# A change to a kernel

A Trainium2 kernel in raw Bass. Each change is traced through the code before it is run; then its result is given, and at the end why.

## The inputs

From the reference program:

~~~python
D_MODEL = 1024
BATCH = 1
SEQ = 512
DEPTH = 1
HEAD_DIM = 128
GDN_HEADS = 4
GDN_QK = GDN_HEADS * HEAD_DIM
GDN_V = GDN_HEADS * HEAD_DIM
GDN_CONV = 4
GDN_CHUNK = 64
NSA_HEADS = 4
NSA_KV_GROUPS = 1
NSA_HPG = NSA_HEADS // NSA_KV_GROUPS
NSA_Q = NSA_HEADS * HEAD_DIM
NSA_KV = NSA_KV_GROUPS * HEAD_DIM
CMP_LEN = 32
CMP_STRIDE = 16
SLC_BLOCK = 64
SLC_TOPK = 16
WINDOW = 512
NSA_Q_BLOCK = 64
FORCE_SCORE = 1.0e4
MEM_LEN = 256
XA_HEADS = 4
XA_HEAD_DIM = D_MODEL // XA_HEADS
D_FF = ((8 * D_MODEL // 3 + 255) // 256) * 256
ROPE_THETA = 10000.0
LN_EPS = 1e-5
RMS_EPS = 1e-6
NEG = -1.0e30
ATTN_SCALE = HEAD_DIM ** -0.5
DN_ALPHA = (2 * DEPTH) ** 0.25
DN_BETA = (8 * DEPTH) ** -0.25
IN_SPLITS = (3 * GDN_QK, GDN_V, GDN_HEADS, GDN_HEADS, NSA_Q, 6 * NSA_KV, 3 * NSA_HEADS, D_MODEL, D_MODEL)
N_IN = sum(IN_SPLITS)
kernel_name = "hybrid_gdn_nsa_deepnorm_block"
~~~

The reference program's inputs, by name, type and shape:

~~~text
x: float32 [1, 512, 1024]
mem: float32 [1, 256, 1024]
positions: int32 [1, 512]
w_in: float32 [1, 1024, 5396]
gdn_conv_w: float32 [1, 4, 1536]
gdn_a_log: float32 [1, 4]
gdn_dt_bias: float32 [1, 4]
gdn_norm_w: float32 [1, 128]
cmp_pos_k: float32 [1, 32, 128]
cmp_pos_v: float32 [1, 32, 128]
cmp_k_w1: float32 [1, 4096, 128]
cmp_k_w2: float32 [1, 128, 128]
cmp_v_w1: float32 [1, 4096, 128]
cmp_v_w2: float32 [1, 128, 128]
w_up_gdn: float32 [1, 512, 1024]
w_up_nsa: float32 [1, 512, 1024]
w_mix_out: float32 [1, 1024, 1024]
ln1_g: float32 [1, 1024]
ln1_b: float32 [1, 1024]
xa_wq: float32 [1, 1024, 1024]
xa_wk: float32 [1, 1024, 1024]
xa_wv: float32 [1, 1024, 1024]
xa_wo: float32 [1, 1024, 1024]
ln2_g: float32 [1, 1024]
ln2_b: float32 [1, 1024]
ffn_w_gate: float32 [1, 1024, 2816]
ffn_w_up: float32 [1, 1024, 2816]
ffn_w_down: float32 [1, 2816, 1024]
ln3_g: float32 [1, 1024]
ln3_b: float32 [1, 1024]
~~~

## The kernel

This version passes the check below. Parts that the changes do not touch are left out, as marked.

~~~python
from contextlib import ExitStack
import concourse.bass as bass
from concourse import mybir
F32 = mybir.dt.float32
F32R = mybir.dt.float32r
I32 = mybir.dt.int32
ALU = mybir.AluOpType
ACT = mybir.ActivationFunctionType
AX_X = mybir.AxisListType.X
P = 128
NEG = -1.0e30
LN_EPS, RMS_EPS = 1e-5, 1e-6
GDN_CONV = 4
CMP_LEN, CMP_STRIDE = 32, 16
C_LEVEL, C_IDENT, C_UPPER, C_ONES, C_CAUSAL, C_CMPADD, C_CMPVALID, C_COLS = 0, 7, 8, 9, 10, 11, 12, 13
TWO_PI = 6.283185307179586
PI_1, PI_2 = 6.28125, 0.0019350051879882812
PI_3 = TWO_PI - PI_1 - PI_2
ROUND = 12582912.0
PI_SAFE = 3.1415925
class Chunk:
    def __init__(self, first, i=0, stride=0):
        self.first, self.i, self.stride = first, i, stride
    def plus(self, k):
        return Chunk(self.first + k, self.i, self.stride)
    @property
    def slot(self):
        return self.first % 2
    def count(self, extra=0):
        return self.first + extra + self.stride * self.i if self.stride else self.first + extra
    def used(self, extra=0):
        return self.count(extra + 1)
    def slot_loads(self):
        n = 16 * (self.first // 2 + 1)
        return n + 16 * (self.stride // 2) * self.i if self.stride else n
class Chain:
    def __init__(self, eng, sem):
        self.eng, self.sem, self.base, self.n = eng, sem, 0, 0
    def do(self, ins):
        self.n += 1
        ins.then_inc(self.sem, 1)
    def wait(self):
        self.eng.wait_ge(self.sem, self.base + self.n)
    def link(self, ins):
        self.do(ins)
        self.wait()
    def loop(self, i, steps):
        self.start, self.steps = self.base + self.n, steps
        self.base, self.n = self.start + i * steps, 0
    def end_loop(self, times):
        assert self.n == self.steps, (self.n, self.steps)
        self.base, self.n = self.start + times * self.steps, 0
def build(nc, x, mem, positions, w_in, gdn_conv_w, gdn_a_log, gdn_dt_bias, gdn_norm_w, cmp_pos_k, cmp_pos_v,
          cmp_k_w1, cmp_k_w2, cmp_v_w1, cmp_v_w2, w_up_gdn, w_up_nsa, w_mix_out, ln1_g, ln1_b,
          xa_wq, xa_wk, xa_wv, xa_wo, ln2_g, ln2_b, ffn_w_gate, ffn_w_up, ffn_w_down, ln3_g, ln3_b, table, out):
    S, D = x.shape[1], x.shape[2]
    ML = mem.shape[1]
    KD = D // P
    R = S // P
    MR = ML // P
    H = gdn_a_log.shape[1]
    HD = gdn_norm_w.shape[1]
    assert HD == P and S == 512 and H == 4 and R == 4
    FF = ffn_w_gate.shape[2]
    KF = FF // P
    N_CMP = S // CMP_STRIDE - CMP_LEN // CMP_STRIDE + 1
    ALPHA = 2.0 ** 0.25
    XH = 4
    XD = D // XH
    COL_A = 3 * H * HD + H * HD
    COL_QN = COL_A + 2 * H
    COL_GN = COL_QN + H * HD + 6 * HD
    COL_GATE = COL_GN + 3 * H
    CH_CONV, CH_Z, CH_NSA, CH_CMP, CH_COMB, CH_MIX = 0, 6, 8, 13, 17, 29
    CH_XK, CH_XV, CH_XQ, CH_XO, CH_FF, CH_DOWN, CH_END = 33, 37, 41, 45, 49, 71, 82
    TR_CONV, TR_Z, TR_NSA, TR_COMB, TR_MIX = 0, 6, 8, 13, 33
    TR_XK, TR_XV, TR_XQ, TR_XO, TR_FF, TR_DOWN = 39, 43, 45, 49, 55, 77
    ctx = ExitStack()
    with ctx:
        def sem(name):
            return ctx.enter_context(nc.semaphore(name))
        KB = 1024
        base = 16512
        def sb(name, shape, dt, at):
            return nc.alloc_sbuf_tensor_at(name, shape, dt, offset=base + at)
        o = [0]
        def fixed(name, shape, dt=F32):
            n = 4
            for s in shape[1:]:
                n *= s
            t = sb(name, shape, dt, o[0])
            o[0] += (n + 31) // 32 * 32
            return t
# ... lines 94 to 104 left out
        RB = (o[0] + 31) // 32 * 32
        def reg(name, shape, at_kb, dt=F32):
            return sb(name, shape, dt, RB + int(at_kb * KB))
# ... lines 108 to 175 left out
        def sm(a, n):
            return small[:, a:a + n]
# ... lines 178 to 195 left out
        banks_all = ctx.enter_context(nc.psum_tensor("banks", [P, 8, 512], F32))
        pb = [banks_all[:, n, :] for n in range(8)]
        w_loaded = [sem("w_loaded0"), sem("w_loaded1")]
        w_hi, w_lo, w_used, tile_ready = sem("w_hi"), sem("w_lo"), sem("w_used"), sem("tile_ready")
# ... lines 200 to 203 left out
        abg_loaded, pos_loaded, par_loaded = sem("abg_loaded"), sem("pos_loaded"), sem("par_loaded")
        def act_split(act, n):
            if n.first >= CH_END:
                return
            act.wait_ge(w_loaded[n.slot], n.slot_loads())
            if n.first >= 2 or n.stride:
                act.wait_ge(w_used, n.used(-1))
            act.activation(whi[:, n.slot], wraw[:, n.slot], ACT.Copy).then_inc(w_hi, 1)
        def act_skip(act, chunks):
            act.sem_inc(w_hi, chunks)
        def pool_skip(pool, n):
            pool.wait_ge(w_used, n.used(1))
            pool.sem_inc(w_lo, 1)
        def lo_split(eng, n):
            eng.wait_ge(w_hi, n.count(1))
            eng.tensor_tensor(wlo[:, n.slot], wraw[:, n.slot], whi[:, n.slot].bitcast(F32),
                              ALU.subtract).then_inc(w_lo, 1)
        def dve_lo_split(dve, n):
            dve.wait_ge(w_lo, n.count())
            lo_split(dve, n)
        def load_chunk(sp, n, src, k, cols):
            if n.first >= 2 or n.stride:
                sp.wait_ge(w_lo, n.count(-1))
                if n.stride:
                    sp.sem_inc(loads_issued, 1)
            sp.dma_start(wraw[:, n.slot, 0:k * cols].rearrange("p (k c) -> p k c", k=k), src)\
              .then_inc(w_loaded[n.slot], 16)
        def rows(w):
            return w[0].rearrange("(k p) c -> p k c", p=P)
        def passes(ps, wt, xt, first, last):
            nc.tensor.matmul(ps, wt[1], xt[0], start=first, stop=False)
            nc.tensor.matmul(ps, wt[0], xt[1], start=False, stop=False)
            return nc.tensor.matmul(ps, wt[0], xt[0], start=False, stop=last)
        def pe_chunk_T(pe, n, act_h, act_l, kt, tiles, banks, n_tok, wait_bank):
            cols = tiles * P
            wh = whi[:, n.slot, 0:kt * cols].rearrange("p (k c) -> p k c", k=kt)
            wl = wlo[:, n.slot, 0:kt * cols].rearrange("p (k c) -> p k c", k=kt)
            pe.wait_ge(w_lo, n.count(1))
            for m in range(tiles):
                wait_bank(m)
                for k in range(kt):
                    c = slice(m * P, (m + 1) * P)
                    last = passes(pb[banks[m]][:, 0:n_tok], (wh[:, k, c], wl[:, k, c]),
                                  (act_h[:, k, :], act_l[:, k, :]), k == 0, k == kt - 1)
                last.then_inc(w_used if m == tiles - 1 else tile_ready, 1)
# ... lines 249 to 264 left out
        STAGGERED = ((0, 0), (0, 1), (1, 0), (0, 2), (1, 1), (0, 3), (1, 2), (1, 3))
        def pe_chunk_pair(pe, n, act_h, act_l, k0, kt, banks, first, between=None):
            for s, r in STAGGERED:
                m = n.plus(s)
                if r == 0:
                    pe.wait_ge(w_lo, m.count(1))
# ... lines 271 to 286 left out
        def pe_turn(pe, key, src, nr, steps=range(KD), bank0=4):
            ps_ready, hi_done, lo_done = turn[key]
            g = R // nr
            for s in steps:
                if s >= 4:
                    pe.wait_ge(lo_done, s - 3)
                for k in range(g * s, g * s + g):
                    for r in range(nr):
                        c = (k % g * nr + r) * P
                        last = nc.tensor.transpose(pb[bank0 + s % 4][:, c:c + P], src[:, r, k * P:(k + 1) * P], ident)
                last.then_inc(ps_ready, 1)
        def turned(s, nt, bank0):
            return pb[bank0 + s % 4].rearrange("p (k t) -> p k t", t=nt)
        def act_turn(act, key, dst, nt, steps=range(KD), bank0=4):
            ps_ready, hi_done, lo_done = turn[key]
            g = S // nt
            for s in steps:
                act.wait_ge(ps_ready, s + 1)
                act.activation(dst[:, g * s:g * s + g, :], turned(s, nt, bank0), ACT.Copy).then_inc(hi_done, 1)
        def dve_turn(dve, key, hi, dst, nt, steps=range(KD), bank0=4):
            ps_ready, hi_done, lo_done = turn[key]
            g = S // nt
            for s in steps:
                dve.wait_ge(hi_done, s + 1)
                k = slice(g * s, g * s + g)
                dve.tensor_tensor(dst[:, k, :], turned(s, nt, bank0), hi[:, k, :].bitcast(F32), ALU.subtract)\
                   .then_inc(lo_done, 1)
        def pe_turn_row(pe, key, src, r, wait_half=lambda a: None):
            for a in range(2):
                wait_half(a)
                for k in range(4):
                    c = (4 * a + k) * P
                    last = nc.tensor.transpose(pb[4 * (1 - a) + r][:, k * P:(k + 1) * P], src[:, r, c:c + P], ident)
                last.then_inc(turn[key][0], 1)
        def turned_row(a, r):
            return pb[4 * (1 - a) + r].rearrange("p (k t) -> p k t", t=P)
        def act_turn_row(act, key, dst, r):
            for a in range(2):
                act.wait_ge(turn[key][0], 2 * r + a + 1)
                act.activation(dst[:, 4 * a:4 * a + 4, r * P:(r + 1) * P], turned_row(a, r), ACT.Copy).then_inc(turn[key][1], 1)
        def dve_turn_row(dve, key, hi, dst, r):
            for a in range(2):
                dve.wait_ge(turn[key][1], 2 * r + a + 1)
                v = (slice(None), slice(4 * a, 4 * a + 4), slice(r * P, (r + 1) * P))
                dve.tensor_tensor(dst[v], turned_row(a, r), hi[v].bitcast(F32), ALU.subtract).then_inc(turn[key][2], 1)
# ... lines 332 to 368 left out
        class Attention:
            ORDER = (0, 1, 3, 2)
            def tile(self, s):
                return self.ORDER[s % R]
            def __init__(self, name, groups, parts, width, key_tiles, scale, probs, probs_T, st):
                self.parts = parts
                self.n, self.width, self.key_tiles, self.scale = groups * R, width, key_tiles, scale
                self.probs, self.probs_T, self.st = probs, probs_T, st.rearrange("p k (s b) -> p k s b", b=2)
                self.s_ps, self.nmax, self.exp, self.scaled, self.t_ps, self.t_done, self.used = (
                    sem(f"{name}_{k}") for k in ("s_ps", "nmax", "exp", "scaled", "t_ps", "t_done", "used"))
        nsa = Attention("nsa", H, 1, lambda t: (t + 1) * P, lambda t: t + 1, HD ** -0.5, pnat, pT, stats[:, :, :])
        xat = Attention("xat", XH // 2, 4, lambda t: ML, lambda t: MR, XD ** -0.5, pxnat, pxT, xstats[:, :, :])
        def pe_attention(pe, at, scores, values, between=None, lag=2):
            for s in range(at.n + lag + 4):
                if between:
                    between(s)
                if s < at.n:
                    if s >= 2:
                        pe.wait_ge(at.exp, s - 1)
                    for b in range(2):
                        last = scores(s // R, b, at.tile(s), pb[4 + 2 * (s % 2) + b])
                    last.then_inc(at.s_ps, 1)
                t = s - lag
                if 0 <= t < at.n:
# ... lines 393 to 395 left out
                    for b in range(2):
                        for k in range(at.key_tiles(at.tile(t))):
# ... lines 398 to 405 left out
        def act_attention(act, at, finish):
            for s in range(at.n + 6):
                if s < at.n:
# ... lines 409 to 411 left out
                    w = at.width(at.tile(s))
# ... lines 413 to 418 left out
                if 0 <= t < at.n:
                    act.wait_ge(at.t_ps, t + 1)
                    g, q = t // R, at.tile(t)
# ... lines 422 to 431 left out
        def dve_attention(dve, ch, at, factor, finish):
            for s in range(at.n + 7):
                if s < at.n:
                    w = at.width(at.tile(s))
# ... lines 436 to 440 left out
                if 0 <= t < at.n:
                    w = at.width(at.tile(t))
                    dve.wait_ge(at.exp, t + 1)
                    ch.link(dve.reciprocal(at.st[:, 2, t, :], at.st[:, 1, t, :]))
                    f = factor(t // R, at.tile(t))
# ... lines 446 to 459 left out
        def _(sp):
# ... lines 461 to 466 left out
            def at(start, n):
                return bass.ds(start, n)
            def loads(n0, steps, src, k, cols):
                if steps // 2 > 1:
                    with sp.Fori(0, steps // 2) as i:
                        for j in range(2):
                            load_chunk(sp, Chunk(n0 + j, i, 2), src(i, j), k, cols)
                    rest = range(steps // 2 * 2, steps)
                else:
                    rest = range(steps)
                for s in rest:
                    load_chunk(sp, Chunk(n0 + s), src(s // 2, s % 2), k, cols)
            nv = GDN_CONV * 3 * H
            sp.dma_start(vec[0:nv, :], gdn_conv_w[0].rearrange("i (t c) -> (i t) c", c=P)).then_inc(vec_loaded, 16)
# ... lines 481 to 491 left out
            sp.wait_ge(abg_zero, 1)
            sp.dma_start(abg_raw[:, :, 0:8], win[:, :, COL_A:COL_A + 8]).then_inc(abg_loaded, 16)
            sp.dma_start(abg_raw[:, :, 8:20], win[:, :, COL_GN:COL_GN + 12]).then_inc(abg_loaded, 16)
            loads(2, 6, lambda i, j: win[:, :, at(512 + i * 512 + j * 256, 256)], KD, 256)
            loads(CH_NSA, 5, lambda i, j: win[:, :, at(COL_QN + i * 512 + j * 256, 256)], KD, 256)
            for s in range(4):
                w1 = (cmp_k_w1, cmp_v_w1)[s // 2][0].rearrange("(l d) c -> d l c", d=P)
                load_chunk(sp, Chunk(CH_CMP + s), w1[:, 16 * (s % 2):16 * (s % 2) + 16, :], 16, P)
            upa, upb = rows(w_up_gdn), rows(w_up_nsa)
            with sp.Fori(0, 2) as i:
                c = Chunk(CH_COMB, i, 6)
                for g, (col, up) in enumerate(((COL_GATE + D, upb), (COL_GATE, upa))):
                    for j in range(2):
                        load_chunk(sp, c.plus(3 * g + j), win[:, :, at(col + i * 512 + j * 256, 256)], KD, 256)
                    load_chunk(sp, c.plus(3 * g + 2), up[:, :, at(i * 512, 512)], H, 512)
            sp.wait_ge(nsa.used, H)
            sp.dma_start(xnat[:, :, :], x_rows).then_inc(xn_loaded, 16)
            sp.wait_ge(oa_done, H)
            sp.dma_start(memnat[:, :, :], mem.rearrange("a (r p) d -> p (a r) d", p=P)).then_inc(mem_loaded, 16)
            def nat(w):
                w = rows(w)
                return lambda i, j: w[:, 4 * j:4 * j + 4, at(i * 512, 512)]
            def chan(w):
                w = rows(w)
                return lambda i, j: w[:, :, at(i * 512 + j * 256, 256)]
            loads(CH_MIX, 4, nat(w_mix_out), 4, 512)
            loads(CH_XK, 4, chan(xa_wk), KD, 256)
            loads(CH_XV, 4, nat(xa_wv), 4, 512)
            loads(CH_XQ, 4, chan(xa_wq), KD, 256)
            loads(CH_XO, 4, nat(xa_wo), 4, 512)
            wg, wu = rows(ffn_w_gate), rows(ffn_w_up)
            loads(CH_FF, 22, lambda i, j: (wg, wu)[j][:, :, at(i * 256, 256)], KD, 256)
            wd = rows(ffn_w_down)
            for s in range(11):
                load_chunk(sp, Chunk(CH_DOWN + s), wd[:, 2 * s:2 * s + 2, :], 2, 1024)
            for r in range(R - 1):
                sp.wait_ge(ln3_rows, r + 1)
                sp.dma_start(out_rows[:, r, :], xnat[:, r, :]).then_inc(out_stored, 16)
            for i in range(2):
                c = slice(i * D // 2, (i + 1) * D // 2)
                sp.wait_ge(ln_done[3], i + 1)
                sp.dma_start(out_rows[:, R - 1, c], xnat[:, R - 1, c]).then_inc(out_stored, 16)
            sp.wait_ge(out_stored, 16 * (R + 1))
        @block.gpsimd
        def _(pool):
            with pool.Fori(0, CH_CMP // 2) as i:
                for j in range(2):
                    lo_split(pool, Chunk(j, i, 2))
            lo_split(pool, Chunk(CH_CMP - 1))
            for s in range(4):
                pool_skip(pool, Chunk(CH_CMP + s))
            lo_split(pool, Chunk(CH_COMB))
            for h in range(H):
                pool.wait_ge(dexp_done, h + 1)
                pool.affine_select(out=decay[:, h, :], in_=decay[:, h, :], compare_op=ALU.is_ge, fill=0.0,
                                   base=0, pattern=[[0, R], [1, P]], channel_multiplier=-1).then_inc(dmask_done, 1)
            for n0, n1 in ((CH_COMB + 1, CH_XO + 3), (CH_XO + 4, CH_END - 1)):
                with pool.Fori(0, (n1 - n0) // 2) as i:
                    for j in range(2):
                        lo_split(pool, Chunk(n0 + j, i, 2))
            for r in range(R - 1):
                pool.wait_ge(ln3_hat, r + 1)
                v = xnat[:, r, :]
                pool.tensor_tensor(v, v, lnp[3][:, 0, :], ALU.mult).then_inc(ln3_pool, 1)
                pool.wait_ge(ln3_pool, r + 1)
                pool.tensor_tensor(v, v, lnp[3][:, 1, :], ALU.add).then_inc(ln3_rows, 1)
        @block.tensor
        def _(pe):
            pe.sem_inc(w_used, 1)
            pe.wait_ge(ident_loaded, 16)
            for r in range(R):
                pe.wait_ge(x_row_loaded[r], 16)
                pe_turn_row(pe, "x", xnat, r)
            pe.wait_ge(turn["x"][2], KD)
            pe.wait_ge(vec_loaded, 64)
            nc.tensor.transpose(pb[4][:, 0:113], vec[:, :], ident[0:113, 0:113]).then_inc(vec_ps, 1)
            with pe.Fori(0, 3) as i:
                for j in range(2):
                    pe_chunk_T(pe, Chunk(CH_CONV + j, i, 2), xh, xl, KD, 2, (2 * j, 2 * j + 1), S,
                               lambda m, j=j: pe.wait_ge(conv_raw, 4 * i + 2 * j + m + 1))
            pe.wait_ge(abg_lo, 1)
            pe.wait_ge(vec_done, 1)
            for k in range(KD):
                last = passes(pb[4][:, :], (abg_h[:, k, :], abg_l[:, k, :]), (xh[:, k, :], xl[:, k, :]), k == 0, k == KD - 1)
            last.then_inc(abg_t, 1)
            for j in range(2):
                if j:
                    pe.wait_ge(abg_tcopied, 1)
                    for c in range(R):
                        last = nc.tensor.transpose(pb[5][:, c * 20:(c + 1) * 20], abgT[:, c * P:(c + 1) * P],
                                                   ident[0:20, 0:20])
                    last.then_inc(abg_ps, 1)
                pe_chunk_T(pe, Chunk(CH_Z + j), xh, xl, KD, 2, (2 * j, 2 * j + 1), S,
                           lambda m, j=j: pe.wait_ge(conv_raw, 12 + 2 * j + m + 1))
            pe.wait_ge(cst_loaded, 32)
            with pe.Fori(0, 2) as i:
                for j in range(2):
                    pe_chunk_T(pe, Chunk(CH_NSA + j, i, 2), xh, xl, KD, 2, (2 * j, 2 * j + 1), S,
                               lambda m, j=j: pe.wait_ge(nsa_copied, 4 * i + 2 * j + m + 1))
                    for m in range(2):
                        pe.wait_ge(sq_done, 4 * i + 2 * j + m + 1)
                        nc.tensor.matmul(pb[6 + m][:, :], ones, sq_t[:, m, :], start=True, stop=True).then_inc(sq_ps, 1)
            pe.wait_ge(g_ready, 1)
            nc.tensor.matmul(pb[5][:, 0:16], upper, g16, start=True, stop=True)
            nc.tensor.matmul(pb[5][:, 16:32], ones, g16, start=True, stop=True).then_inc(gc_ps, 1)
            pe_chunk_T(pe, Chunk(CH_NSA + 4), xh, xl, KD, 2, (0, 1), S,
                       lambda m: pe.wait_ge(nsa_copied, 8 + m + 1))
            def turn_units(bank, tile):
                for c in range(R):
                    last = nc.tensor.transpose(bank[:, c * P:(c + 1) * P], qkvT[:, tile, c * P:(c + 1) * P], ident)
                last.then_inc(kv_ps, 1)
            pe.wait_ge(l2_done, 1)
            pe.wait_ge(nsa_copied, 14)
            for h in range(H):
                turn_units(pb[h], H + h)
            pe.wait_ge(rln_done, 2 * H)
            for s in range(4):
# ... lines 609 to 704 left out
            def head(h):
                return slice(h * P, (h + 1) * P)
            def v_intra(c):
                if c >= 2:
                    pe.wait_ge(v_done, c - 1)
                for h in range(H):
                    t = slice(c * P, (c + 1) * P)
                    last = nc.tensor.matmul(pb[3 * (c % 2)][:, head(h)], Yinv[:, h, t], vnat[:, h, t],
                                            start=h == 0, stop=c == 0 and h == H - 1)
                return last
            def turn_probs(t, bank):
                pe.wait_ge(cs_p, t + 1)
                for h in range(H):
                    last = nc.tensor.transpose(bank[0:32, head(h)], pcmp[:, t, h, :], ident)
                last.then_inc(ct_ps, 1)
# ... lines 720 to 764 left out
            def between(s):
                if s == 2:
                    for t in (2, 3):
                        turn_probs(t, pb[t])
                    pe.wait_ge(ct_done, R)
                    pe.wait_ge(o_done, R)
                if s == nsa.n + 1:
                    pe.wait_ge(nsa.exp, nsa.n)
                    pe.wait_ge(osq_done, R)
                    for h in range(H):
                        nc.tensor.matmul(pb[4 + h][:, :], ones, rms_t[:, h, :], start=True, stop=True).then_inc(osq_ps, 1)
            def scores(h, b, t, ps):
                w = (t + 1) * P
                nc.tensor.matmul(ps[:, 0:w], nsaT[:, h, t * P:(t + 1) * P], nsaT[:, 6 + 2 * b, 0:w], start=True, stop=False)
                return nc.tensor.matmul(ps[:, w - P:w], ident_r[:, :], causal_r[:, :], start=False, stop=True)
            def values(h, part, pt):
                bank = pb[h % 2]
                if part == 0:
                    if h >= 2:
                        pe.wait_ge(dve_freed, h - 1)
                    nc.tensor.matmul(bank[:, :], vcmp[0:N_CMP, :], pcT[0:N_CMP, h, :], start=True, stop=False)
                for b, k in (((0, 0),), ((0, 1), (0, 2), (0, 3)), ((1, 0), (1, 1)), ((1, 2), (1, 3)))[part]:
                    last = nc.tensor.matmul(bank[:, k * P:S], nsaT[:, 7 + 2 * b, k * P:(k + 1) * P], pt[:, b, k, k * P:S],
                                            start=False, stop=(b, k) == (1, R - 1))
                if part == 3:
                    last.then_inc(nsa.used, 1)
# ... lines 791 to 794 left out
            def gate_bank(i, g, j, m):
                if (g, j, m) == (0, 0, 1):
                    pe.wait_ge(dve_freed, H)
                pe.wait_ge(act_freed, 8 * i + 4 * g + 2 * j + m + 1)
            with pe.Fori(0, 2) as i:
                for g, (ah, al) in enumerate(((obh, obl), (oah, oal))):
                    c = Chunk(CH_COMB + 3 * g, i, 6)
                    for j in range(2):
                        pe_chunk_T(pe, c.plus(j), xh, xl, KD, 2, (2 * j, 2 * j + 1), S,
                                   lambda m, j=j, g=g: gate_bank(i, g, j, m))
                    pe.wait_ge(*((oa_done, H) if g else (oln_done, H)))
                    pe_chunk_T(pe, c.plus(2), ah, al, H, 4, (4, 5, 6, 7), S,
                               lambda m, g=g: pe.wait_ge(dve_freed, 8 * i + 4 * g + m + 1))
            pe.wait_ge(act_freed, 5 * H)
# ... lines 809 to 830 left out
            with pe.Fori(0, 2) as i:
                for j in range(2):
                    pe_chunk_T(pe, Chunk(CH_XQ + j, i, 2), xh, xl, KD, 2, (2 * j, 2 * j + 1), S,
                               lambda m, j=j: pe.wait_ge(q_done, 4 * i + 2 * j + m + 1))
            def rest_of_q(s):
                if s == 2:
                    pe.wait_ge(q_done, 12)
            def xscores(g, b, t, ps):
                h = 2 * g + b
                for d in range(2):
                    c, q = 2 * h + d, slice(t * P, (t + 1) * P)
                    last = passes(ps[:, 0:ML], (qh[:, c, q], ql[:, c, q]), (kmh[:, c, :], kml[:, c, :]), d == 0, d == 1)
                return last
            def xvalues(g, part, pt):
                c = 4 * g + part
                if c >= 2:
                    pe.wait_ge(ox_lo, c - 1)
                for k in range(MR):
                    last = nc.tensor.matmul(pb[c % 2][:, :], vm[:, k, c * P:(c + 1) * P], pt[:, part // 2, k, :],
                                            start=k == 0, stop=k == MR - 1)
                last.then_inc(xat.used, 1)
            pe_attention(pe, xat, xscores, xvalues, rest_of_q)
            pe.wait_ge(xat.exp, xat.n)
            for s in range(2):
                pe.wait_ge(ox_lo, XH * (s + 1))
                pe_chunk_nat(pe, Chunk(CH_XO + s), xh, xl, 4 * s, 4, R, 4, s == 0, s == 1)
            pe.wait_ge(xat.t_done, xat.n)
            def turn_x2(s, r):
                if (s, r) in ((0, 3), (1, 3)):
                    t = s
                    pe.wait_ge(ln_done[2], t + 1)
                    pe_turn_row(pe, "x2", xnat, t)
            pe_chunk_pair(pe, Chunk(CH_XO + 2), xh, xl, 0, 4, (0,), True, turn_x2)
            pe.wait_ge(ln_done[2], 3)
            pe_turn_row(pe, "x2", xnat, 2)
# ... lines 866 to 888 left out
        def _(act):
            ch = Chain(act, act_chain)
            act.sem_inc(conv_raw, 4)
            act_split(act, Chunk(0))
            for r in range(R):
                act_turn_row(act, "x", xh, r)
            act.wait_ge(vec_ps, 1)
            act.activation(vecT[:, :], pb[4][:, 0:113], ACT.Copy).then_inc(vec_done, 1)
            act_split(act, Chunk(1))
            act.wait_ge(rope_arg, 1)
            act.activation(cosT[:, :], rope_t[1][:, :], ACT.Sin).then_inc(rope_act, 1)
# ... lines 900 to 902 left out
            def tile_done(n, m, tiles, ready):
                if m == tiles - 1:
                    act.wait_ge(w_used, n.used(1))
                else:
                    act.wait_ge(tile_ready, ready + m + 1)
            with act.Fori(0, 3) as i:
                for j in range(2):
                    n = Chunk(CH_CONV + j, i, 2)
                    for m in range(2):
                        tile_done(n, m, 2, TR_CONV + 2 * i + j)
                        act.wait_ge(conv_done, 4 * i + 2 * j + m + 1)
                        act.activation(pads[:, 2 * j + m, 16:16 + S], pb[2 * j + m][:, :], ACT.Copy).then_inc(conv_raw, 1)
                    act_split(act, n.plus(2))
            act.wait_ge(abg_t, 1)
            act.activation(abgT[:, :], pb[4][0:20, :], ACT.Copy).then_inc(abg_tcopied, 1)
            for j in range(2):
                n = Chunk(CH_Z + j)
                for m in range(2):
                    tile_done(n, m, 2, TR_Z + j)
                    act.activation(zT[:, 2 * j + m, :], pb[2 * j + m][:, :], ACT.Silu).then_inc(nsa_copied, 1)
                act_split(act, n.plus(2))
                if j == 0:
                    act.wait_ge(conv_done, 4 + 3 * H)
# ... lines 926 to 937 left out
            for i in range(2):
                for j in range(2):
# ... lines 940 to 947 left out
                    if n.first + 2 < CH_CMP:
                        act_split(act, n.plus(2))
                    for m in range(2):
                        act.wait_ge(sq_ps, 4 * i + 2 * j + m + 1)
# ... lines 952 to 970 left out
            for h in range(H):
# ... lines 972 to 977 left out
                if h >= 2:
                    act_split(act, Chunk(CH_COMB + h - 2))
            for h in range(H):
                act.wait_ge(gcb_ps, h + 1)
# ... lines 982 to 1002 left out
            def turned_probs(t, bank):
                act.wait_ge(ct_ps, t + 1)
                act.activation(pcT[:, :, t * P:(t + 1) * P], bank[0:32, :].rearrange("p (h q) -> p h q", h=H),
                               ACT.Copy).then_inc(ct_done, 1)
            for c in range(R):
                t = slice(c * P, (c + 1) * P)
                if c < 2:
                    act.wait_ge(vs_ps, c + 1)
                    act.activation(nsaT[:, 7 + 2 * c, :], pb[6 + c][:, :], ACT.Copy).then_inc(vs_done, 1)
                else:
                    turned_probs(c - 2, pb[4 + c])
                act.wait_ge(o_ps, c + 1)
                act.activation(oT[:, :, t], pb[1].rearrange("p (h t) -> p h t", h=H), ACT.Copy).then_inc(o_done, 1)
                act.wait_ge(cs_sub, c + 1)
                act.activation(pcmp[:, c, :, :], pcmp[:, c, :, :], ACT.Exp, scale=HD ** -0.5).then_inc(cs_exp, 1)
                act.wait_ge(o_done, c + 1)
                act.activation(rms_t[:, :, t], oT[:, :, t], ACT.Square).then_inc(osq_done, 1)
            for t in (2, 3):
                turned_probs(t, pb[t])
            def nsa_hi(h, part):
                if part == 3:
                    act.wait_ge(nsa.used, h + 1)
                    act.activation(obh[:, h, :], pb[h % 2][:, :], ACT.Copy).then_inc(act_freed, 1)
            act_attention(act, nsa, nsa_hi)
            for h in range(H):
                act.wait_ge(osq_ps, h + 1)
                act.activation(rms_t[:, h, :], pb[4 + h][:, :], ACT.Ln, scale=1.0 / HD, bias=eps_rms).then_inc(oln_done, 1)
            act.wait_ge(oln_done, H)
            act.activation(rms_t[:, :, :], rms_t[:, :, :], ACT.Exp, scale=-0.5).then_inc(orn_done, 1)
            with act.Fori(0, 2) as i:
                for g in range(2):
                    for j in range(2):
                        n = Chunk(CH_COMB + 3 * g + j, i, 6)
                        for m in range(2):
                            tile_done(n, m, 2, TR_COMB + 10 * i + 5 * g + j)
                            act.wait_ge(dve_freed, 8 * i + 4 * g + 2 * j + m + 1)
                            act.activation(gate[:, 2 * j + m, :], pb[2 * j + m][:, :], ACT.Sigmoid).then_inc(act_freed, 1)
                        act_split(act, n.plus(2))
                    act_split(act, Chunk(CH_COMB + 3 * g + 4, i, 6))
            act.wait_ge(y_done, 4 + KD)
            def norm_params(k, g, b):
                act.dma_start(lnp[k][:, 0, :], g[0].partition_broadcast(P)).then_inc(lnp_loaded[k], 16)
                act.dma_start(lnp[k][:, 1, :], b[0].partition_broadcast(P)).then_inc(lnp_loaded[k], 16)
            norm_params(1, ln1_g, ln1_b)
            norm_params(2, ln2_g, ln2_b)
            for s in range(4):
                if s == 3:
                    act_turn(act, "mem", mh, ML, range(4), bank0=0)
                act_split(act, Chunk(CH_MIX + s + 2))
            def std(k, r):
                act.wait_ge(ln_var[k], r + 1)
                act.activation(lnsd[:, r:r + 1], lnag[:, 2 * r + 1:2 * r + 2], ACT.Sqrt, bias=eps_ln).then_inc(ln_std[k], 1)
            act.sem_inc(km_done, 4)
            for s in range(4):
                std(1, s)
                n = Chunk(CH_XK + s)
                for m in range(2):
                    tile_done(n, m, 2, TR_XK + s)
                    act.activation(kmh[:, 2 * s + m, :], pb[2 * (s % 2) + m][:, 0:ML], ACT.Copy).then_inc(km_hi, 1)
                act_split(act, n.plus(2))
            act_turn(act, "x1", xh, S, range(0, 4))
            for s in range(4):
                n = Chunk(CH_XV + s)
                if s % 2:
                    for m in range(MR):
                        tile_done(n, m, MR, TR_XV + s // 2)
                        act.activation(vm[:, m, (s // 2) * 512:(s // 2 + 1) * 512], pb[2 * (s // 2) + m][:, :],
                                       ACT.Copy).then_inc(vm_done, 1)
                act_split(act, n.plus(2))
                if s == 0:
                    act_turn(act, "x1", xh, S, range(4, KD))
            act.sem_inc(q_done, 4)
            with act.Fori(0, 2) as i:
                for j in range(2):
                    n = Chunk(CH_XQ + j, i, 2)
                    for m in range(2):
                        tile_done(n, m, 2, TR_XQ + 2 * i + j)
                        act.activation(qh[:, bass.ds(4 * i + 2 * j + m, 1), :], pb[2 * j + m].unsqueeze(1),
                                       ACT.Copy).then_inc(q_hi, 1)
                    act_split(act, n.plus(2))
            def x_hi(g, part):
                c = 4 * g + part
                act.wait_ge(xat.used, c + 1)
                act.activation(xh[:, c, :], pb[c % 2][:, :], ACT.Copy).then_inc(ox_hi, 1)
            act_attention(act, xat, x_hi)
            norm_params(3, ln3_g, ln3_b)
            act_split(act, Chunk(CH_XO + 2))
            act_split(act, Chunk(CH_XO + 3))
            std(2, 0)
            std(2, 1)
            act_turn_row(act, "x2", xh, 0)
            act_split(act, Chunk(CH_FF))
            act_turn_row(act, "x2", xh, 1)
            std(2, 2)
            std(2, 3)
            act_turn_row(act, "x2", xh, 2)
            act_split(act, Chunk(CH_FF + 1))
            act_turn_row(act, "x2", xh, 3)
            act.sem_inc(ff_silu, 2)
            with act.Fori(0, KF // 2) as i:
                for m in range(2):
                    tile_done(Chunk(CH_FF, i, 2), m, 2, TR_FF + 2 * i)
                    act.wait_ge(ff_done, 2 * i + m + 1)
                    act.activation(silu_t[:, m, :], pb[m][:, :], ACT.Silu).then_inc(ff_silu, 1)
                act_split(act, Chunk(CH_FF + 2, i, 2))
                act_split(act, Chunk(CH_FF + 3, i, 2))
            for s in range(9):
                act_split(act, Chunk(CH_DOWN + s + 2))
            for r in range(R):
                std(3, r)
                if r < R - 1:
                    act.wait_ge(ln3_factors, r + 1)
                    act.activation(xnat[:, r, :], xnat[:, r, :], ACT.Identity, bias=lnmr[:, r:r + 1],
                                   scale=lnrs[:, r:r + 1]).then_inc(ln3_hat, 1)
        @block.vector
        def _(dve):
# ... lines 1119 to 1142 left out
            def tile_done(n, m, tiles, ready):
                if m == tiles - 1:
                    dve.wait_ge(w_used, n.used(1))
                else:
                    dve.wait_ge(tile_ready, ready + m + 1)
# ... lines 1148 to 1182 left out
            def rope(x3, cosb, sinb, t, done):
                n2 = P // 2
                ch.do(dve.tensor_tensor(t[0:n2], x3[n2:P], sinb(n2, P), ALU.mult))
                ch.link(dve.tensor_tensor(t[n2:P], x3[0:n2], sinb(0, n2), ALU.mult))
                ch.link(dve.tensor_tensor(x3, x3, cosb, ALU.mult))
                dve.tensor_tensor(x3, x3, t, ALU.add).then_inc(done, 1)
# ... lines 1189 to 1215 left out
            def per_unit(v, h):
                return v.rearrange("p (c h) -> p c h", h=H)[:, :, h:h + 1].to_broadcast([P, R, P])
            def units(t):
                return t.rearrange("p (c i) -> p c i", c=R)
# ... lines 1220 to 1250 left out
            def level(l):
                return cst[:, bass.ds(l * P, P)].unsqueeze(1).to_broadcast([P, R, P])
# ... lines 1253 to 1273 left out
            def cmp_scores(t):
                pv = pcmp[:, t, :, 0:N_CMP]
                ma = cm_a[:, 4 * t:4 * t + 4]
                dve.wait_ge(cs_ps, t + 1)
                sc = pb[4 + t % 2][:, 0:P].rearrange("p (h n) -> p h n", h=H)[:, :, 0:N_CMP]
                ch.link(dve.tensor_tensor(pv, sc, cmpadd[:, t:t + 1, 0:N_CMP].to_broadcast([P, H, N_CMP]), ALU.add))
                ch.link(dve.tensor_reduce(ma, pv, AX_X, ALU.max))
                dve.tensor_tensor(pv, pv, ma.unsqueeze(2).to_broadcast([P, H, N_CMP]), ALU.subtract).then_inc(cs_sub, 1)
            def cmp_probs(t):
                pc = pcmp[:, t, :, :]
                pv = pc[:, :, 0:N_CMP]
                ma, mb = cm_a[:, 4 * t:4 * t + 4], cm_b[:, 4 * t:4 * t + 4]
                dve.wait_ge(cs_exp, t + 1)
                ch.link(dve.tensor_reduce(ma, pv, AX_X, ALU.add))
                ch.link(dve.reciprocal(mb, ma))
                g = gsig.rearrange("p (c h b) -> p c h b", h=H, b=3)[:, t, :, 0]
                ch.link(dve.tensor_tensor(mb, mb, g, ALU.mult))
                ch.link(dve.tensor_tensor(pv, pv, mb.unsqueeze(2).to_broadcast([P, H, N_CMP]), ALU.mult))
                dve.tensor_tensor(pc, pc, cmpvalid[:, t:t + 1, :].to_broadcast([P, H, 32]), ALU.mult).then_inc(cs_p, 1)
# ... lines 1293 to 1318 left out
            def nsa_lo(h, part):
                if part < 3:
                    return
                dve.wait_ge(act_freed, h + 1)
                dve.tensor_tensor(obl[:, h, :], pb[h % 2][:, :], obh[:, h, :].bitcast(F32), ALU.subtract).then_inc(dve_freed, 1)
            def branch_gate(h, t):
                c = t * 3 * H + 3 * h + 1
                return gsig[:, c:c + 2]
# ... lines 1327 to 1336 left out
            with dve.Fori(0, 2) as i:
                ch.loop(i, 4 * 2)
                for g in range(2):
                    n = Chunk(CH_COMB + 3 * g + 2, i, 6)
                    for m in range(4):
                        dve.wait_ge(act_freed, 4 + 8 * i + 4 * g + m + 1)
# ... lines 1343 to 1356 left out
            def norm(k, tile, bank, halves, after_half=lambda: None, beside_std=lambda r: None):
                st = lnst.rearrange("p (r a b) -> p r a b", a=2, b=6)
                sums = [0]
                def total(hf, r):
                    idx, nn = tile(hf, r)
                    if idx is None:
                        dve.wait_ge(w_used, Chunk(nn).used())
                    else:
                        dve.wait_ge(tile_ready, idx)
                    c = slice(hf * 512, (hf + 1) * 512)
                    dve.scalar_tensor_tensor(out=xnat[:, r, c], in0=xnat[:, r, c], scalar=ALPHA,
                                             in1=pb[bank(hf) + r][:, :], op0=ALU.mult, op1=ALU.add).then_inc(ln_sum[k], 1)
                    sums[0] += 1
                    dve.wait_ge(ln_sum[k], sums[0])
                    ch.do(dve.bn_stats(st[:, r, hf, :], xnat[:, r, c]))
                if halves:
                    for r in range(R):
                        total(0, r)
                    after_half()
                for r in range(R):
                    for hf in range(1 if halves else 0, 2):
                        total(hf, r)
                    ch.wait()
                    dve.bn_aggr(lnag[:, 2 * r:2 * r + 2], lnst[:, 12 * r:12 * r + 12]).then_inc(ln_var[k], 1)
                    beside_std(r)
                    if r == 0:
                        dve.wait_ge(lnp_loaded[k], 32)
                    dve.wait_ge(ln_var[k], r + 1)
                    dve.wait_ge(ln_std[k], r + 1)
                    mean, rs = lnag[:, 2 * r:2 * r + 1], lnrs[:, r:r + 1]
                    ch.do(dve.reciprocal(rs, lnsd[:, r:r + 1]))
                    if k == 3 and r < R - 1:
                        ch.wait()
                        dve.scalar_tensor_tensor(out=lnmr[:, r:r + 1], in0=mean, scalar=-1.0, in1=rs,
                                                 op0=ALU.mult, op1=ALU.mult).then_inc(ln3_factors, 1)
                        continue
                    n = 2 if r == R - 1 and k > 1 else 1
                    for i in range(n):
                        c = slice(i * D // n, (i + 1) * D // n)
                        v = xnat[:, r, c]
                        ch.link(dve.scalar_tensor_tensor(out=v, in0=v, scalar=mean, in1=lnp[k][:, 0, c],
                                                         op0=ALU.subtract, op1=ALU.mult))
                        dve.scalar_tensor_tensor(out=v, in0=v, scalar=rs, in1=lnp[k][:, 1, c],
                                                 op0=ALU.mult, op1=ALU.add).then_inc(ln_done[k], 1)
            def proj_order(tr, n0):
                return lambda hf, r: (tr + 3 * hf + r + 1, None) if r < R - 1 else (None, n0 + 2 * hf + 2)
            dve.wait_ge(xn_loaded, 16)
            def km_lo(s):
                for m in range(2):
                    c = 2 * s + m
                    dve.wait_ge(km_hi, c + 1)
                    dve.tensor_tensor(kml[:, c, :], pb[2 * (s % 2) + m][:, 0:ML], kmh[:, c, :].bitcast(F32),
                                      ALU.subtract).then_inc(km_done, 1)
            norm(1, proj_order(TR_MIX, CH_MIX), lambda hf: 4 * hf, True,
                 after_half=lambda: dve_turn(dve, "mem", mh, ml, ML, range(4), bank0=0),
                 beside_std=lambda r: km_lo(r - 1) if r else None)
            km_lo(R - 1)
            dve_turn(dve, "x1", xh, xl, S)
            with dve.Fori(0, 2) as i:
                for m in range(4):
                    dve.wait_ge(q_hi, 4 * i + m + 1)
                    t = bass.ds(4 * i + m, 1)
                    dve.tensor_tensor(ql[:, t, :], pb[m].unsqueeze(1), qh[:, t, :].bitcast(F32), ALU.subtract)\
                       .then_inc(q_done, 1)
            def x_lo(g, part):
                c = 4 * g + part
                dve.wait_ge(ox_hi, c + 1)
                dve.tensor_tensor(xl[:, c, :], pb[c % 2][:, :], xh[:, c, :].bitcast(F32), ALU.subtract).then_inc(ox_lo, 1)
            dve_attention(dve, ch, xat, lambda g, t: None, x_lo)
            norm(2, proj_order(TR_XO, CH_XO), lambda hf: 4 * (1 - hf), True,
                 after_half=lambda: dve_lo_split(dve, Chunk(CH_XO + 3)),
                 beside_std=lambda r: dve_turn_row(dve, "x2", xh, xl, r - 1) if 0 < r < R - 1 else None)
            for r in (R - 2, R - 1):
                dve_turn_row(dve, "x2", xh, xl, r)
            dve.wait_ge(turn["x2"][2], KD)
            dve.sem_inc(ff_done, 2)
            with dve.Fori(0, KF // 2) as i:
                ch.loop(i, 2 * 2)
                for m in range(2):
                    tile_done(Chunk(CH_FF + 1, i, 2), m, 2, TR_FF + 2 * i + 1)
                    dve.wait_ge(ff_silu, 2 * i + m + 3)
                    ch.link(dve.tensor_tensor(silu_t[:, m, :], silu_t[:, m, :], pb[2 + m][:, :], ALU.mult))
                    t = bass.ds(2 * i + m, 1)
                    ch.link(dve.tensor_copy(hh[:, t, :], silu_t[:, m:m + 1, :]))
                    dve.tensor_tensor(hl[:, t, :], silu_t[:, m:m + 1, :], hh[:, t, :].bitcast(F32),
                                      ALU.subtract).then_inc(ff_done, 1)
            ch.end_loop(KF // 2)
            def down_order(hf, r):
                m = 2 * r + hf
                return (TR_DOWN + m + 1, None) if m < 2 * R - 1 else (None, CH_END)
            dve_lo_split(dve, Chunk(CH_END - 1))
            norm(3, down_order, lambda hf: 4 * (1 - hf), False)
_INS = ["x", "mem", "positions", "w_in", "gdn_conv_w", "gdn_a_log", "gdn_dt_bias", "gdn_norm_w", "cmp_pos_k",
        "cmp_pos_v", "cmp_k_w1", "cmp_k_w2", "cmp_v_w1", "cmp_v_w2", "w_up_gdn", "w_up_nsa", "w_mix_out",
        "ln1_g", "ln1_b", "xa_wq", "xa_wk", "xa_wv", "xa_wo", "ln2_g", "ln2_b", "ffn_w_gate", "ffn_w_up",
        "ffn_w_down", "ln3_g", "ln3_b"]
def constant_table():
    import numpy as np
    t = np.zeros((P, C_COLS * P + 5), np.float32)
    i = np.arange(P)[:, None]
    j = np.arange(P)[None, :]
    for l in range(7):
        b = 1 << l
        t[:, l * P:(l + 1) * P] = (i // (2 * b) == j // (2 * b)) & (i // b % 2 == 1) & (j // b % 2 == 0)
    t[:, C_IDENT * P:(C_IDENT + 1) * P] = i == j
    t[:, C_UPPER * P:(C_UPPER + 1) * P] = i <= j
    t[:, C_ONES * P:(C_ONES + 1) * P] = 1.0
    t[:, C_CAUSAL * P:(C_CAUSAL + 1) * P] = np.where(j <= i, 0.0, NEG)
    n = np.arange(32)[None, None, :]
    tok = np.arange(4)[None, :, None] * P + np.arange(P)[:, None, None]
    valid = (CMP_STRIDE * n + CMP_LEN - 1 <= tok) & (n < 31)
    t[:, C_CMPADD * P:(C_CMPADD + 1) * P] = np.where(valid, 0.0, NEG).reshape(P, P)
    t[:, C_CMPVALID * P:(C_CMPVALID + 1) * P] = valid.reshape(P, P)
    half = P // 2
    inv = np.float32(10000.0) ** (-np.arange(half, dtype=np.float32) / np.float32(half))
# ... lines 1472 to 1475 left out
def kernel(**inputs):
# ... lines 1477 to 1482 left out
    for name in _INS:
        a = np.ascontiguousarray(inputs[name])
        arrays[f"in_{name}"] = a
        args.append(nc.dram_tensor(f"in_{name}", a.shape, mb.dt.from_np(a.dtype), kind="ExternalInput").ap())
    table = constant_table()
    arrays["table"] = table
    args.append(nc.dram_tensor("table", table.shape, mb.dt.float32, kind="ExternalInput").ap())
    shape = tuple(inputs["x"].shape)
    args.append(nc.dram_tensor("out_0", shape, mb.dt.float32, kind="ExternalOutput").ap())
# ... lines 1492 to 1495 left out
~~~

## The check

Each version is built for the chip and then run in the instruction-level simulator with its race detector on. The run must end, and the outputs must be finite and agree with the reference within bounds. A version can fail by a data race, a semaphore race, a deadlock, NaN or inf, wrong values, a read of memory that it has not written, or a refusal by the build. The simulator fills memory that was never written with NaN and refuses most reads of bytes that still belong to an earlier tile.

## Change 1, to the kernel above

~~~diff
--- before.py
+++ after.py
@@ -545,10 +545,12 @@
                 pool.wait_ge(dexp_done, h + 1)
                 pool.affine_select(out=decay[:, h, :], in_=decay[:, h, :], compare_op=ALU.is_ge, fill=0.0,
                                    base=0, pattern=[[0, R], [1, P]], channel_multiplier=-1).then_inc(dmask_done, 1)
-            for n0, n1 in ((CH_COMB + 1, CH_XO + 3), (CH_XO + 4, CH_END - 1)):
+            for n0, n1 in ((CH_COMB + 1, CH_XQ - 1), (CH_XQ, CH_XO + 3), (CH_XO + 4, CH_END - 1)):
                 with pool.Fori(0, (n1 - n0) // 2) as i:
                     for j in range(2):
                         lo_split(pool, Chunk(n0 + j, i, 2))
+                if (n1 - n0) % 2:
+                    lo_split(pool, Chunk(n1 - 1))
             for r in range(R - 1):
                 pool.wait_ge(ln3_hat, r + 1)
                 v = xnat[:, r, :]
@@ -1058,8 +1060,9 @@
                 n = Chunk(CH_XK + s)
                 for m in range(2):
                     tile_done(n, m, 2, TR_XK + s)
+                    if m:
+                        act_split(act, n.plus(2))
                     act.activation(kmh[:, 2 * s + m, :], pb[2 * (s % 2) + m][:, 0:ML], ACT.Copy).then_inc(km_hi, 1)
-                act_split(act, n.plus(2))
             act_turn(act, "x1", xh, S, range(0, 4))
             for s in range(4):
                 n = Chunk(CH_XV + s)
@@ -1412,6 +1415,7 @@
                  beside_std=lambda r: km_lo(r - 1) if r else None)
             km_lo(R - 1)
             dve_turn(dve, "x1", xh, xl, S)
+            dve_lo_split(dve, Chunk(CH_XQ - 1))
             with dve.Fori(0, 2) as i:
                 for m in range(4):
                     dve.wait_ge(q_hi, 4 * i + m + 1)
~~~

### Trace

1. Hunks.
 - Pool ranges: (18, 48) becomes (18, 40) and (41, 48), plus a tail `lo_split(pool, Chunk(n1 - 1))` for odd lengths. Touches `wraw`, `whi`, `wlo`, `w_hi`, `w_lo`.
 - ScalarE, XK loop: `act_split(act, n.plus(2))` moves between the m = 1 `tile_done` and the second `kmh` copy. Touches `whi`, `w_hi`, `km_hi`.
 - VectorE: `dve_lo_split(dve, Chunk(CH_XQ - 1))`, chunk 40, after the x1 turn. Touches `wlo` slot 0, `w_lo`.

2. Does every chunk get exactly one lo split? Range (18, 40) has 22 chunks, 11 trips, 18 to 39. VectorE takes 40. Range (41, 48) has 7: three trips give 41/42, 43/44, 45/46, and the tail gives 47. VectorE keeps 48; (49, 81) is even and gives 49 to 80; VectorE keeps 81. No chunk is lost or doubled. Slots: `Chunk(41, i, 2)` is slot 1 and `Chunk(42, i, 2)` is slot 0, matching parity. The tail 47 waits `w_hi >= 48`. Coverage is exact.

3. Can the moved split in the XK loop block? For s = 0, n = 33: `tile_done(n, 1, 2, ...)` waits `w_used >= 35`; split 35 needs `w_used >= 35` and the load of 35. That load waits `w_lo >= 34`, the lo of chunk 33, done before PE used it. For s = 3, split 38 needs the load gated on `w_lo >= 37`, chunk 36, likewise done. The second `km_hi` increment comes a little later, and `km_lo` still waits `km_hi >= c + 1`. Pool's splits 33 to 38 wait only on `w_hi`. No cycle appears here.

4. Can chunk 40 on VectorE deadlock? It waits `w_lo >= 40` (lo of 39, by Pool) and `w_hi >= 41`, which `act_split` of 40 gives at XV s = 1. ScalarE has finished x1 steps 4 to 7 by then, so the x1 turn's `hi_done` waits are met. The buffer `wlo` slot 0 is free: split 40 on ScalarE waited `w_used >= 40`, meaning chunk 38 was used. That access closes.

5. `w_lo` is a counter, so value 41 should mean chunks 0 to 40 are split. Is Pool's increment for 41 ordered after VectorE's for 40? `lo_split(pool, Chunk(41, ...))` waits only `w_hi >= 42`. That comes from `act_split(act, n.plus(2))` at XV s = 2 (n = 39), which waits `w_loaded[1]` and `w_used >= 41`. The load of 41 waits `w_lo >= 40`, so lo of 39 suffices. `w_used >= 41` means PE has used chunk 39. None of these printed waits includes chunk 40's lo split.

6. Could PE's use of 39 imply lo 40? The call for XV lies in left-out lines 809 to 830, and the chunk helpers are partly hidden. In `pe_chunk_pair`, `STAGGERED` would reach (1, 0), waiting on the second chunk's lo, before the first finishes at (0, 3). That order would close the question. But it runs four rows per chunk, while XV has MR = 2 rows. TR_XV to TR_XQ allows two ready counts for four chunks, one per pair, and ScalarE evacuates `range(MR)` tiles on odd s. That fits the per-chunk form with separate row counts, as `pe_chunk_nat(..., R, 4, s == 0, s == 1)` is called for XO. There chunk 39 finishes on its own lo, `w_lo >= 40`.

7. Could the x1 turn order it? VectorE issues split 40 after its last `lo_done` increment, so any wait on that turn precedes the split. Until chunk 41 is split, only `w_lo` announces split 40.

8. Consequence: with VectorE late, Pool's split 41 takes `w_lo` from 40 to 41. PE's `w_lo >= 41` for chunk 40 then passes with `wlo` slot 0 still holding chunk 38. SP's load of 42 also waits `w_lo >= 41` and may overwrite `wraw` slot 0 while VectorE reads it. The Trainium skill's overview page says engines run in parallel and synchronize only through semaphores, so the different queues supply no order.

9. Do 48 and 49 have the same hole? Split 49 on ScalarE follows `act_turn_row(act, "x2", xh, 0)`, fed by PE after `ln_done[2] >= 1`. VectorE issues that after `after_half`, where split 48 sits; PE also uses the XO + 2 / XO + 3 pair staggered. Chunk 81 has no successor. The 47 to 48 step closes by `dve.wait_ge(w_lo, n.count())`. Chunk 40 alone lacks such a chain.

10. Forecast: the increments of `w_lo` for 40 (VectorE) and 41 (Pool) are unordered, and waits for 41 on PE and SP can be met by either. The semaphore race is met first; the data races on `wlo` and `wraw` follow from it. The remaining doubt is the hidden XV call.

Verdict before the run: it fails with a semaphore race (chance of passing: 12 in 100).

### Result

The version failed with a semaphore race.

~~~text
SemaphoreRace: Pool (I-549) increments semaphore 103:w_lo from 41 to 42 and is not ordered after SP (I-392)'s wait for it >= 41, which can be met by DVE (I-5758) (incremented it to 41) and also by this update: on hardware the wait may pass after either.
~~~

## Trying a fix

Steps 5 and 8 found it: Pool's split of chunk 41 raises `w_lo` from 41 to 42 without following the DVE increment to 41 for chunk 40, on which SP's load of 42 waits. Pool needs a wait for `n0` where each range takes over, 49 included.

~~~diff
--- before.py
+++ after.py
@@ -547,4 +547,5 @@
                                    base=0, pattern=[[0, R], [1, P]], channel_multiplier=-1).then_inc(dmask_done, 1)
             for n0, n1 in ((CH_COMB + 1, CH_XQ - 1), (CH_XQ, CH_XO + 3), (CH_XO + 4, CH_END - 1)):
+                pool.wait_ge(w_lo, n0)
                 with pool.Fori(0, (n1 - n0) // 2) as i:
                     for j in range(2):
~~~

The wait for 41 puts Pool's increment to 42 after VectorE's to 41, so waits for 41 really cover chunk 40. The waits are for 18, 41 and 49, the counts before each range. VectorE's split 40 needs only `w_lo` 40, `w_hi` 41 and the finished x1 turn, none of which needs split 41, so no cycle is visible. Left-out PE lines and a fault hidden behind this one remain the risk. Chance of passing: 90 in 100.

The patched version passed the check.

The pass confirms that with `pool.wait_ge(w_lo, n0)` no race is reported and no deadlock follows; the patched version was not run on a chip. The patch cures the fault and keeps all three moves. Only the wait for 41 is needed: 18 repeats Pool's own order, and 49 was already ordered, as step 9 says, so the cause's "49 included" overstates. Pool gives up splitting 41 while VectorE still splits 40. No other place needs mending.

## Why change 1 failed

A wait for a count is safe from an increment it did not count if that increment is ordered after the wait or after the increments it counted; the message shows neither holds here. Before the change Pool split 40 and 41 from one queue in order. A chip could be harmed (not run): `wraw` slot 0 overwritten before VectorE reads it, or chunk 38's `wlo` used by PE.

The trace in hindsight. Step 5 decided it, and the message matches it. Step 6 rested partly on left-out lines for the XV call; the message bears its conclusion out, since a PE wait for chunk 40's lo before chunk 39 was used up would have ordered Pool's increment after VectorE's. Step 8's overwrites and PE's early pass were not shown, since the message names only SP's wait. Step 9's handover from 48 to 49 was not tested alone: the patched version adds a wait there, though the kernel before the change passed without one.

To carry over. When one step of a counted semaphore moves to another engine, check that the next increment is ordered after the moved one, by its own waits or through other engines, or else after each wait that the moved one is meant to meet. A wait placed before the moved step orders only its predecessor.
